# A change to a kernel

A Trainium2 kernel in raw Bass. Each change is traced through the code before it is run; then its result is given, and at the end why.

## The inputs

From the reference program:

~~~python
D_MODEL = 1024
BATCH = 1
SEQ = 256
DEPTH = 1
CHUNK = 64
N_MEM = 256
EPS = 1e-6
ROPE_THETA = 10000.0
RET_HEADS = 4
RET_DK = 64
RET_DV = 128
SWA_HEADS = 4
SWA_KV_HEADS = 2
SWA_DH = 64
SWA_WINDOW = 128
SWA_WIN_CHUNKS = SWA_WINDOW // CHUNK
MEM_HEADS = 4
MEM_DH = 64
N_EXPERTS = 32
TOP_K = 4
D_EXPERT = D_MODEL
SWIGLU_LIMIT = 7.0
SWIGLU_ALPHA = 1.702
MOE_BLOCK = 256
RET_QK_W = RET_HEADS * RET_DK
RET_V_W = RET_HEADS * RET_DV
SWA_Q_W = SWA_HEADS * SWA_DH
SWA_KV_W = SWA_KV_HEADS * SWA_DH
MEM_Q_W = MEM_HEADS * MEM_DH
MEM_KV_W = 2 * MEM_HEADS * MEM_DH
MIX_WIDTH = RET_V_W + SWA_Q_W + MEM_Q_W
IN_SPLITS = (RET_QK_W, RET_QK_W, RET_V_W, RET_V_W, SWA_Q_W, SWA_KV_W, SWA_KV_W, MEM_Q_W)
IN_WIDTH = RET_QK_W * 2 + RET_V_W * 2 + SWA_Q_W + SWA_KV_W * 2 + MEM_Q_W
kernel_name = "hybrid_retention_swa_memory_moe_block"
_drawn_inputs = setup_inputs
def setup_inputs(seed: int = 0) -> dict:
    key = jax.random.key(seed)
    ks = jax.random.split(key, 24)
    f32 = jnp.float32
    nrm = lambda k, shape, s: jax.random.normal(k, shape, f32) * s
    gain = lambda k, shape: 1.0 + 0.02 * jax.random.normal(k, shape, f32)
    x = jax.random.normal(ks[0], (BATCH, SEQ, D_MODEL), f32)
    mem = jax.random.normal(ks[1], (BATCH, N_MEM, D_MODEL), f32)
    offsets = jax.random.randint(ks[2], (BATCH, 1), 0, 64, dtype=jnp.int32) * CHUNK
    positions = (offsets + jnp.arange(SEQ, dtype=jnp.int32)[None, :]).astype(jnp.int32)
    return {
        "x": x,
        "mem": mem,
        "positions": positions,
        "g_mix": gain(ks[3], (DEPTH, D_MODEL)),
        "g_mem": gain(ks[4], (DEPTH, D_MODEL)),
        "w_in": nrm(ks[5], (DEPTH, D_MODEL, IN_WIDTH), D_MODEL ** -0.5),
        "w_mem_kv": nrm(ks[6], (DEPTH, D_MODEL, MEM_KV_W), D_MODEL ** -0.5),
        "swa_q_gain": gain(ks[7], (DEPTH, SWA_DH)),
        "swa_k_gain": gain(ks[8], (DEPTH, SWA_DH)),
        "swa_sinks": nrm(ks[9], (DEPTH, SWA_HEADS), 0.5),
        "mem_q_gain": gain(ks[10], (DEPTH, MEM_DH)),
        "mem_k_gain": gain(ks[11], (DEPTH, MEM_DH)),
        "w_out": nrm(ks[12], (DEPTH, MIX_WIDTH, D_MODEL), MIX_WIDTH ** -0.5),
        "g_ffn": gain(ks[13], (DEPTH, D_MODEL)),
        "w_router": nrm(ks[14], (DEPTH, D_MODEL, N_EXPERTS), D_MODEL ** -0.5),
        "b_router": nrm(ks[15], (DEPTH, N_EXPERTS), 0.01),
        "w_up": nrm(ks[16], (DEPTH, N_EXPERTS, D_MODEL, 2 * D_EXPERT), D_MODEL ** -0.5),
        "b_up": nrm(ks[17], (DEPTH, N_EXPERTS, 2 * D_EXPERT), 0.01),
        "w_down": nrm(ks[18], (DEPTH, N_EXPERTS, D_EXPERT, D_MODEL), D_EXPERT ** -0.5),
        "b_down": nrm(ks[19], (DEPTH, N_EXPERTS, D_MODEL), 0.01),
    }
def setup_inputs(seed=0):
    import zlib
    import numpy as np
    out = dict(_drawn_inputs(seed))
    spreads = {}
    factors = {'g_mem': 7.977,
     'swa_q_gain': 19.191,
     'swa_k_gain': 27.685,
     'swa_sinks': 8.0,
     'mem_q_gain': 6.196,
     'mem_k_gain': 5.577,
     'b_up': 36.727,
     'b_down': 42.49,
     'g_ffn': 4.505,
     'b_router': 7.242}
    for name, (base, spread) in spreads.items():
        noise = np.random.default_rng([zlib.crc32(name.encode()), seed]).standard_normal(out[name].shape)
        drawn = base * np.exp(spread * noise) if base else spread * noise
        out[name] = __import__('jax').numpy.asarray(drawn.astype(out[name].dtype))
    for name, factor in factors.items():
        out[name] = (out[name] * factor).astype(out[name].dtype)
    return out
~~~

## The kernel

This version passes the check below. Parts that the changes do not touch are left out, as marked.

~~~python
from contextlib import ExitStack
import numpy as np
import concourse.bass as bass
from concourse import mybir
P = 128
CHUNK = 64
EPS = 1e-6
ROPE_THETA = 10000.0
RET_HEADS, RET_DV = 4, 128
SWA_HEADS, SWA_KV_HEADS = 4, 2
MEM_HEADS = 4
DH = 64
# ... lines 13 to 19 left out
SLOTS = 64
RING = 12
SLOT_COLS = 4096
# ... lines 23 to 33 left out
CONST_WIDTHS = {"ident": P, "iota": SLOTS, "half": 2, "row": 18, "before": P, "inv": DH // 2, "band": 6, "dist": 3 * P}
# ... lines 35 to 42 left out
ROW_COLS = 0
for _name, _width in ROW_WIDTHS.items():
    ROW_AT[_name] = (ROW_COLS, ROW_COLS + _width)
    ROW_COLS += _width
def shape_constants(n_experts):
# ... lines 48 to 52 left out
    put("ident", np.eye(P))
# ... lines 54 to 65 left out
    put("iota", np.broadcast_to(np.arange(SLOTS), (P, SLOTS)))
    put("before", p[:, None] < p[None, :])
    put("half", np.broadcast_to(np.arange(2), (P, 2)))
    pair = np.arange(18) % (n_experts // 2)
    put("row", p[:, None] % n_experts - 2.0 * pair[None, :])
    return c
def layer_kernel(nc, x, mem, x_turned, mem_turned, positions, w_mq, w_in, w_mem_kv, small_params, w_out_rows, w_router, w_moe, b_up,
                 b_down, constants, out):
    _, S, D = x.shape
    E = w_router.shape[2]
    F = b_up.shape[2] // 2
    TILES = S // P
    KD = D // P
    KF = F // P
    PAIRS = E // 2
    BLOCKS = S // SLOTS
    N = 512
# ... lines 83 to 90 left out
    RESULT_BANKS = (4, 5, 6, 7)
    assert (S, D, F, E) == (256, 1024, 1024, P // 4) and mem.shape[1] == S
    MIX_CHUNKS = 8
    UP_CHUNKS = KD
    DOWN_CHUNKS = KF // 2
    PAIR_CHUNKS = UP_CHUNKS + DOWN_CHUNKS
# ... lines 97 to 103 stand in the diff
    FIRST_PIECES = (0, 1, 2, 4, 6, KD)
    GAIN_COLS = 3 * KD
    FILLING = 8
    with ExitStack() as ctx:
        def sb(name, shape, dt=F32):
            return ctx.enter_context(nc.sbuf_tensor(name, shape, dt))
        def sem(name):
            return ctx.enter_context(nc.semaphore(name))
        psum = ctx.enter_context(nc.psum_tensor("psum", [P, 8, N], F32))
        everything = sb("everything", [P, RING * SLOT_COLS + 7896])
        count_i = everything[0:1, RING * SLOT_COLS + 7895:].bitcast(I32)
        ring = everything[:, 0:RING * SLOT_COLS].rearrange("p (s c) -> p s c", s=RING)
        at = [RING * SLOT_COLS]
# ... lines 117 to 120 left out
        def tiles(a, t=TILES):
            return a.rearrange("p (t n) -> p t n", t=t)
        def taken(slot, *widths):
            at, parts = slot * SLOT_COLS, []
# ... lines 125 to 127 left out
            assert at <= (slot + 1) * SLOT_COLS
# ... lines 129 to 132 left out
        bup_rows = carve(N)
        gatesT = tiles(carve(TILES * P))
        gates = tiles(carve(TILES * E))
        place = tiles(carve(TILES * (BLOCKS * E + 2)))
# ... lines 137 to 140 left out
        back = tiles(carve(TILES * P))
        expert_start = at[0]
        XT_cols, actT_cols, Y, sig = carve(KD * P), carve(KF * P), carve(D), carve(N)
        XT, actT = (a.rearrange("p (k s) -> p k s", k=KD) for a in (XT_cols, actT_cols))
        glu, lin = Y[:, 0:N], Y[:, N:2 * N]
        def borrowed(buffer, *widths):
            at, parts = 0, []
            for n in widths:
                parts.append(buffer[:, at:at + n])
                at += n
            assert at <= buffer.shape[1]
            return parts
        angle, cos2, sin2, cosr, sinr, pos_f = borrowed(XT_cols, 4 * TILES * (DH // 2), *[TILES * DH] * 4, TILES)
        angle = angle.rearrange("p (a t n) -> p a t n", a=4, t=TILES)
        cos2, sin2, cosr, sinr = (tiles(a) for a in (cos2, sin2, cosr, sinr))
        pos_i = pos_f.bitcast(I32)
        wr, param, router = borrowed(actT_cols, KD * E, ROW_COLS, TILES * E * 5 + SLOTS)
        wr = wr.rearrange("p (k e) -> p k e", k=KD)
        logits, chosen, spared, powers, spots = (tiles(router[:, i * TILES * E:(i + 1) * TILES * E]) for i in range(5))
        iota_one = router[:, TILES * E * 5:]
        ones, before, small, late_const = borrowed(Y, P, P, 224, CONST_COLS - EARLY_CONSTS)
        dist = late_const[:, CONST_AT["dist"][0] - EARLY_CONSTS:]
        swa_gain, = borrowed(sig, 6 * DH)
        swa_gain = swa_gain.rearrange("p (h d) -> p h d", h=6)
# ... lines 165 to 167 left out
        w_group = [everything[:, n * SLOT_COLS:(n + 1) * SLOT_COLS] for n in (1, 2, 3, 9)]
        w_mem = everything[:, 10 * SLOT_COLS:11 * SLOT_COLS]
# ... lines 170 to 175 left out
        hT_and_gains = everything[:, 12 * SLOT_COLS - KD * S:12 * SLOT_COLS + GAIN_COLS]
# ... lines 177 to 193 left out
        slots = [ring[:, s, :] for s in range(RING)]
# ... lines 195 to 218 left out
        def parameter(name):
            lo, hi = ROW_AT[name]
            return param[:, lo:hi]
        ident = constant("ident")
# ... lines 223 to 228 left out
        bup_in, bdown_in, out_written = sem("bup_in"), sem("bdown_in"), sem("out_written")
        w_mq_in, w_mem_in = sem("w_mq_in"), sem("w_mem_in")
        w_group_in, w_out_in = [sem(f"w_group_in{n}") for n in range(3)], [sem(f"w_out_in{n}") for n in range(2)]
        two_in = [sem(f"two_in{d}") for d in range(TWOS)]
        odd_in = [sem(f"odd_in{j}") for j in (1, 3, 5, 7, 9)]
        tenth_half_in = sem("tenth_half_in")
        quarters_in = [sem(f"quarter_in{i}") for i in range(4)]
# ... lines 236 to 239 left out
        sums = {n: sem(f"sums_{n}") for n in ("mk", "mq", "swa", "ret")}
# ... lines 241 to 246 left out
        swa_done, swa_qk_ready, sv_ready = sem("swa_done"), sem("swa_qk_ready"), sem("sv_ready")
# ... lines 248 to 269 left out
        sel_first = sem("sel_first")
        sel_ready, gated_ready, whose_ready = sem("sel_ready"), sem("gated_ready"), sem("whose_ready")
        biased, gathered, xt_ready = sem("biased"), sem("gathered"), sem("xt_ready")
        glu_ready, lin1_ready = sem("glu_ready"), sem("lin1_ready")
# ... lines 274 to 280 stand in the diff
        down_half, y_ready, combined, y_added = sem("down_half"), sem("y_ready"), sem("combined"), sem("y_added")
        def pair_used(q):
            return q * PAIR_CHUNKS + (MIX_CHUNKS + PAIR_CHUNKS)
        block = ctx.enter_context(nc.Block())
        def overflowing(eng):
            eng.wait_ge(count_ready, 1)
            return eng.value_load(count_i[0:1, 0:1], min_val=0, max_val=S) > SLOTS
        def further_blocks(eng, pair):
            with eng.Fori(0, BLOCKS - 1) as b:
                with eng.Fori(0, PAIRS) as p:
                    pair(b * PAIRS + p, p)
        def x_piece(i):
            return slice((KD - FIRST_PIECES[i + 1]) * S, (KD - FIRST_PIECES[i]) * S + (0 if i else GAIN_COLS))
        @block.sync
        def _(sp):
            for i, (k0, k1) in enumerate(zip(FIRST_PIECES, FIRST_PIECES[1:])):
                if i > 0:
                    sp.dma_start(hT_and_gains[:, x_piece(i)], x_turned[:, x_piece(i)]).then_inc(xT_in[i], 16)
                part = slice((KD - k1) * N, (KD - k0) * N)
                sp.dma_start(w_group[3][:, part], w_in[3, :, part]).then_inc(swa_w_in[i], 16)
# ... lines 301 to 303 left out
            sp.dma_start(param, small_params).then_inc(params_in, 16)
            sp.dma_start(slots[0][:, 0:2048], w_mq).then_inc(w_mq_in, 16)
# ... lines 306 to 314 left out
            sp.dma_start(wr, w_router[0].rearrange("(k p) e -> p k e", p=P)).then_inc(router_in, 16)
            def two_chunks(idx):
                return w_moe[bass.ds(idx, 1)].rearrange("o r c -> (o r) c")
            def chunk(n):
                return w_moe[n // 2, :, n % 2 * SLOT_COLS:(n % 2 + 1) * SLOT_COLS]
            def first_chunk(j):
                sp.dma_start(slots[j], chunk(j)).then_inc(two_in[j // 2], 16)
# ... lines 322 to 341 left out
            for i, part in enumerate((slice(SLOT_COLS // 2, SLOT_COLS), slice(0, SLOT_COLS // 2))):
# ... lines 343 to 346 left out
                sp.dma_start(slots[LATE_SLOT][:, part], chunk(LATE_SLOT)[:, part]).then_inc(two_in[LATE_SLOT // 2], 16)
            sp.wait_ge(routed, TILES)
            first_chunk(11)
            def wait_used(q, j):
                sp.wait_ge(slot_used, q * PAIR_CHUNKS + (MIX_CHUNKS - PAIR_CHUNKS + j + 1))
            def credit(d):
                for arrived in (odd_in[d],) if d < TWOS - 1 else (tenth_half_in, *quarters_in):
                    sp.sem_inc(arrived, 16)
            def second_pair():
                halves = 1
                for place, j in enumerate(FIRST_ORDER[:SINGLES]):
                    pieces = SECOND_PIECES.get(j, (0, 4))
                    for c0, c1 in zip(pieces, pieces[1:]):
# ... lines 360 to 364 left out
                        part = slice(c0 * SLOT_COLS // 4, c1 * SLOT_COLS // 4)
                        sp.dma_start(slots[j][:, part], chunk(PAIR_CHUNKS + j)[:, part]).then_inc(two_in[j // 2], 16)
                for d in range(SINGLES // 2, TWOS):
                    wait_used(1, 2 * d + 1)
                    sp.dma_start(two_slots[d], two_chunks(TWOS + d)).then_inc(two_in[d], 16)
                for d in range(TWOS):
                    credit(d)
            def pair(q, p, single=0):
                for d in range(TWOS):
                    if d < single:
                        for i, done in enumerate((two_in[d], odd_in[d])):
                            wait_used(q, 2 * d + i)
                            sp.dma_start(slots[2 * d + i], chunk(q * PAIR_CHUNKS + 2 * d + i)).then_inc(done, 16)
                    else:
# ... lines 379 to 384 stand in the diff
                    wait_used(q, i)
                    sp.dma_start(slots[i], chunk(q * PAIR_CHUNKS + i)).then_inc(done, 16)
                for d in range(1, TWOS - 1):
# ... lines 388 to 413 stand in the diff
                        sp.wait_ge(y_added, 2 * n + t + 1)
                        sp.dma_start(out[0, t * P:(t + 1) * P, n * N:(n + 1) * N], xy[:, t, n * N:(n + 1) * N]
                                     ).then_inc(out_written, 16)
            second_pair()
            pair(2, 2, single=3)
            pair(3, 3, single=3)
            with sp.Fori(4, PAIRS - 2) as q:
                pair(q, q)
            pair_before_last()
            last_pair()
            with sp.If(overflowing(sp)):
                further_blocks(sp, lambda r, p: pair(r + PAIRS, p))
# ... lines 426 to 430 left out
        def _(pool):
# ... lines 432 to 438 left out
            def root(name, summed, done, ss, rs, width):
                n = ss.shape[1]
                pool.wait_ge(summed, done)
# ... lines 442 to 460 left out
        def _(act):
            act.dma_start(hT_and_gains[:, x_piece(0)], x_turned[:, x_piece(0)]).then_inc(xT_in[0], 16)
            def row_squares(name, src, ss, arrived, other):
                for t in range(TILES):
                    act.wait_ge(arrived[t], 16)
                    if t > 0:
                        act.wait_ge(squares[name], t)
                    nc.scalar.activation(other, src[:, t], ACT.Square, accum_out=ss[:, t:t + 1]
# ... lines 469 to 472 left out
            for k in range(KD):
                nc.scalar.activation(memT[:, k], memT[:, k], ACT.Copy, scale=norm_gain[:, KD + k:KD + k + 1]
# ... lines 475 to 490 left out
            for t in range(TILES):
# ... lines 492 to 494 left out
                nc.scalar.activation(mv[:, t], psum[:, 5 + t, 256:512], ACT.Copy, scale=rs_mem[:, t:t + 1]
                                     ).then_inc(mv_ready, 1)
            for t in range(TILES):
# ... lines 498 to 500 left out
                nc.scalar.activation(sv[:, t], psum[:, t, 384:512], ACT.Copy, scale=rs_x[:, t:t + 1]
                                     ).then_inc(sv_ready, 1)
            def take_rv(t):
                act.wait_ge(rv_done, t + 1)
                nc.scalar.activation(rv[:, t], psum[:, RV_BANKS[t]], ACT.Copy, scale=rs_x[:, t:t + 1]
                                     ).then_inc(rv_ready, 1)
            take_rv(0)
            for n, (dst, b) in enumerate(((mkT, 5), (mqT, 6), (sqT, 0))):
                act.wait_ge(turnedA, n + 1)
                nc.scalar.activation(dst, psum[:, b].rearrange("p (g n) -> p g n", g=2), ACT.Copy
                                     ).then_inc(turnsA_ready, 1)
            act.wait_ge(turnedA, 4)
            nc.scalar.activation(skT, psum[:, 1, 0:256], ACT.Copy).then_inc(turnsA_ready, 1)
# ... lines 514 to 525 left out
            for n, (dst, b) in enumerate(((rqT, 2), (rkT, 7))):
                act.wait_ge(turnedB, n + 1)
                nc.scalar.activation(dst, psum[:, b].rearrange("p (g n) -> p g n", g=2), ACT.Copy
                                     ).then_inc(turnsB_ready, 1)
            for h in range(SWA_HEADS):
                act.wait_ge(swa_max_ready, h + 1)
                for t, (lo, hi) in enumerate(((0, P), (P, 3 * P))):
# ... lines 533 to 538 left out
            for h in range(MEM_HEADS):
                act.wait_ge(memP_turned, h + 1)
                nc.scalar.activation(memPT[:, h], psum[:, HEAD_BANKS[h]].rearrange("p (b n) -> p b n", b=2), ACT.Copy
                                     ).then_inc(memPT_ready, 1)
            for t in range(TILES):
                act.wait_ge(ret_read, t + 1)
                nc.scalar.activation(tmpA[:, t * N:(t + 1) * N], psum[:, RET_O_BANKS[t]], ACT.Square
                                     ).then_inc(squares["ret"], 1)
            for h in range(SWA_HEADS):
                act.wait_ge(swaP_turned, h + 1)
                nc.scalar.activation(swaPT[:, h], psum[:, HEAD_BANKS[h], 0:3 * P], ACT.Copy).then_inc(swaPT_ready, 1)
            act.wait_ge(mem_read, 1)
            nc.scalar.activation(catT[:, 6:8], psum[:, 3].rearrange("p (g n) -> p g n", g=2), ACT.Copy
                                 ).then_inc(cat_mem, 1)
            for n in range(4):
                act.dma_start(bup_rows[n * E:(n + 1) * E, :], b_up[0, :, n * N:(n + 1) * N]).then_inc(bup_in, 16)
            act.wait_ge(swa_read, 1)
            nc.scalar.activation(catT[:, 4:6], psum[:, 4].rearrange("p (g n) -> p g n", g=2), ACT.Copy
                                 ).then_inc(cat_swa, 1)
            for t in range(TILES):
# ... lines 559 to 567 stand in the diff
                if n == 1:
                    act.wait_ge(squares["ffn"], t + 1)
                spare = XT_cols[:, t * N:(t + 1) * N]
                nc.scalar.activation(spare, xy[:, t, n * N:(n + 1) * N], ACT.Square, accum_out=ss_half[:, c:c + 1]
                                     ).then_inc(squares["ffn"], 1)
            square_half(0)
            square_half(1)
            for t in range(TILES):
                square_half(2 + t)
                act.wait_ge(top_ready, t + 1)
                nc.scalar.activation(powers[:, t], logits[:, t], ACT.Exp, bias=top_neg[:, t:t + 1])
# ... lines 579 to 587 stand in the diff
                    if i == 0:
# ... lines 589 to 594 stand in the diff
                                         ).then_inc(actT_ready, 1)
# ... lines 596 to 601 stand in the diff
                    for lo, hi, ready in parts:
# ... lines 603 to 609 stand in the diff
        @block.vector
        def _(dve):
            V = nc.vector
            count = [0]
# ... lines 614 to 617 left out
            def turned_gain(dst, src, gain0, k0, kn, n):
                g = norm_gain[:, gain0 + k0:gain0 + k0 + kn].unsqueeze(2).to_broadcast([P, kn, n])
                return V.tensor_tensor(dst, src.rearrange("p (k n) -> p k n", k=kn), g, ALU.mult)
            for i, k in enumerate(reversed(range(KD))):
# ... lines 622 to 634 left out
            for part in (TWO_PI_HI, TWO_PI_MID, TWO_PI_LO):
                step(V.scalar_tensor_tensor(out=angle[:, 0:2], in0=turns[:], scalar=-part, in1=angle[:, 0:2],
# ... lines 637 to 648 left out
            for t in range(TILES):
                V.tensor_scalar(cosr[:, t], cos2[:, t], rs_x[:, t:t + 1], None, ALU.mult)
                last = V.tensor_scalar(sinr[:, t], sin2[:, t], rs_x[:, t:t + 1], None, ALU.mult)
            last.then_inc(rotation_ready, 1)
# ... lines 653 to 658 left out
            def head_sums(name, src, ss, done, n):
                dve.wait_ge(squares[name], done)
                V.tensor_reduce(ss, heads(src, n), AX_X, ALU.add).then_inc(sums[name], 1)
            def normed(dst, src, rs, row_rs, n):
                step(V.tensor_scalar(rs, rs, row_rs, None, ALU.mult))
                return V.tensor_tensor(heads(dst, n), heads(src, n), per_head(rs, n), ALU.mult)
# ... lines 665 to 677 left out
            def rotate(dst, src, swapped, cos, sin, n):
                src, dst, swapped = heads(src, n), heads(dst, n), heads(swapped, n)
                for lo, hi in ((0, 32), (32, 64)):
                    last = V.tensor_tensor(swapped[:, :, lo:hi], src[:, :, 32 - lo:64 - lo],
                                           over_heads(sin[:, lo:hi], n), ALU.mult)
                step(last)
                step(V.tensor_tensor(dst, src, over_heads(cos, n), ALU.mult))
# ... lines 685 to 688 left out
            for t in range(TILES):
# ... lines 690 to 698 left out
                rotate(sqk[:, t], sqk[:, t], rope_s[:, t], cos2[:, t], sin2[:, t], 6).then_inc(swa_qk_ready, 1)
# ... lines 700 to 738 left out
            for h in range(SWA_HEADS):
# ... lines 740 to 743 left out
                for t, (lo, hi) in enumerate(((0, P), (P, 3 * P))):
# ... lines 745 to 754 left out
            def add_mixed(c):
# ... lines 756 to 758 left out
                for lo, hi, ready in parts:
                    part = xy[:, t, n * N + lo:n * N + hi]
                    V.tensor_tensor(part, psum[:, MIXED_BANKS[c], lo:hi], part, ALU.add).then_inc(ready, 1)
# ... lines 762 to 793 left out
            def place_and_select(t):
# ... lines 795 to 797 left out
                for e in range(2):
                    last = V.tensor_scalar(sel[:, t, e * SLOTS:(e + 1) * SLOTS], iota_one, spots[:, t, e:e + 1],
                                           rs_ffn[:, t:t + 1], ALU.is_equal, ALU.mult)
                last.then_inc((sel_first, sel_ready)[t], 1)
# ... lines 802 to 817 left out
            def build_sel(q):
                for t in range(TILES):
                    for e in range(2):
                        last = V.tensor_scalar(sel[:, t, e * SLOTS:(e + 1) * SLOTS], constant("iota"),
                                               place[:, t, bass.ds(2 * q + e, 1)], rs_ffn[:, t:t + 1],
                                               ALU.is_equal, ALU.mult)
                last.then_inc(sel_ready, 1)
            def build_gated(q, p):
                for t in range(TILES):
                    for e in range(2):
                        last = V.tensor_scalar(gated[:, t, e * SLOTS:(e + 1) * SLOTS], constant("iota"),
                                               place[:, t, bass.ds(2 * q + e, 1)], gates[:, t, bass.ds(2 * p + e, 1)],
                                               ALU.is_equal, ALU.mult)
                last.then_inc(gated_ready, 1)
# ... lines 832 to 834 left out
            for b in range(BLOCKS):
                last = V.tensor_scalar(place[:, :, b * E:(b + 1) * E], spots, -1.0 - b * SLOTS, None, ALU.add)
# ... lines 837 to 845 left out
            def pair(q, p, first=False):
                if not first:
                    for i in range(2):
                        take_gathered(q, i)
                build_sel(q + 1)
                if not first:
                    dve.wait_ge(back_ready, q)
                build_gated(q, p)
                for i in range(2):
                    dve.wait_ge(up_done, 4 * q + (2 * i + 1))
                    V.tensor_scalar(glu, psum[:, i], LIMIT, None, ALU.min).then_inc(glu_ready, 1)
                    dve.wait_ge(up_done, 4 * q + (2 * i + 2))
                    V.tensor_scalar(lin, psum[:, 2 + i], LIMIT, -LIMIT, ALU.min, ALU.max).then_inc(up_read, 1)
                    dve.wait_ge(up_read, 2 * q + (i + 1))
                    V.scalar_tensor_tensor(out=lin, in0=lin, scalar=1.0, in1=glu, op0=ALU.add, op1=ALU.mult
                                           ).then_inc(lin1_ready, 1)
                    dve.wait_ge(lin1_ready, 2 * q + (i + 1))
                    dve.wait_ge(sig_ready, 2 * q + (i + 1))
                    V.tensor_tensor(sig, lin, sig, ALU.mult).then_inc(act_ready, 1)
                    if i == 0:
                        dve.wait_ge(act_ready, 2 * q + 1)
                        dve.wait_ge(biased, q + 1)
                        build_whose(p + 1)
            def add_result(done):
                for c in range(4):
                    n, t = c // 2, c % 2
                    dve.wait_ge(combined, done - 3 + c)
                    part = xy[:, t, n * N:(n + 1) * N]
                    V.tensor_tensor(part, psum[:, RESULT_BANKS[c]], part, ALU.add).then_inc(y_added, 1)
# ... lines 875 to 883 left out
        def _(pe):
            def turn(dst, src):
                n = src.shape[0]
                return pe.transpose(dst, src, ident[0:n, 0:n])
# ... lines 888 to 913 left out
            def project(n, t, b, done, steps=range(KD), used=0):
# ... lines 915 to 920 left out
                if k == KD - 1:
                    mm.then_inc(done, 1)
# ... lines 923 to 926 left out
            def turn_heads(src, b, groups, done):
# ... lines 928 to 931 left out
                mm.then_inc(done, 1)
# ... lines 933 to 937 left out
            pe.wait_ge(swa_qk_ready, 2)
# ... lines 939 to 1015 left out
            for h in range(SWA_HEADS):
                pe.wait_ge(swaP_ready, 2 * h + 2)
                pe.wait_ge(memPT_ready, h + 1)
                for c in range(3):
                    mm = turn(psum[:, HEAD_BANKS[h], c * P:(c + 1) * P], swaP[:, h, c * P:(c + 1) * P])
                mm.then_inc(swaP_turned, 1)
            for g in range(2):
                pe.wait_ge(swaPT_ready, 2 * g + 2)
                for c, (t, b) in enumerate(((0, 0), (1, 0), (1, 1))):
                    for r in range(2):
                        h = 2 * g + r
                        first = g * 256 + t * P
                        mm = pe.matmul(psum[r * DH:(r + 1) * DH, 4, first:first + P], sv[:, b, g * DH:(g + 1) * DH],
# ... lines 1029 to 1042 left out
            def turn_h2(c):
# ... lines 1044 to 1048 left out
                for k in range(4):
                    first = (4 * i + k) * P
# ... lines 1051 to 1053 left out
                    mm = turn(psum[:, bank, col * P:(col + 1) * P], xy[:, t, first:first + P])
                    if k == 0 and c in (1, 3):
                        mm.then_inc(slot_used, 1)
                    elif c == 3 and k == 1:
                        mm.then_inc(h2_half, 1)
                mm.then_inc(h2_turned, 1)
            def route(t, steps=range(KD)):
                for k in steps:
                    if t == 1 and k == 4:
                        pe.wait_ge(h2T_half, 1)
                    elif k % 4 == 0 or (t == 1 and k == 6):
                        pe.wait_ge(h2T_ready, 2 * (k // 4) + t + 1)
                    mm = pe.matmul(psum[:, ROUTE_BANKS[t], 0:E], hT[:, k, t * P:(t + 1) * P], wr[:, k],
# ... lines 1067 to 1069 left out
            def count(t):
                pe.wait_ge(chosen_ready, t + 1)
                here = psum[:, ROUTE_BANKS[t], 64:64 + E]
# ... lines 1073 to 1080 left out
            for t in range(TILES):
                pe.wait_ge(ret_gated, t + 1)
                for h in range(RET_HEADS):
                    c = t * N + h * P
                    mm = turn(psum[:, 5 + t, h * P:(h + 1) * P], tmpB[:, c:c + P])
# ... lines 1086 to 1105 left out
            def bias(p, banks, start=False):
                for n in banks:
                    rows = slice(n * E, (n + 1) * E)
                    mm = pe.matmul(psum[:, n], whose[rows, :], bup_rows[rows, :], start=start, stop=False,
                                   skip_group_check=True)
# ... lines 1111 to 1120 left out
            def gather_first(t, ks):
                pe.wait_ge((sel_first, sel_ready)[t], 1)
                for k in ks:
                    c = (k % 4) * P
                    mm = pe.matmul(psum[:, FIRST_GATHER_BANKS[k // 4], c:c + P], xy[:, t, k * P:(k + 1) * P], sel[:, t],
                                   start=t == 0 and k == ks[0], stop=t == 1, skip_group_check=True)
# ... lines 1127 to 1132 left out
            bias(0, (0, 2), start=True)
            gather_first(1, range(KD // 2))
            pe.matmul(psum[:, 4, 256:256 + E], ones, chosen[:, 0], start=True, stop=False)
            pe.matmul(psum[:, 4, 256:256 + E], ones, chosen[:, 1], start=False, stop=True).then_inc(counted, 1)
# ... lines 1137 to 1161 stand in the diff
                    mm = turn(psum[:, TURN_BANKS[i], k * P:(k + 1) * P], sig[:, k * P:(k + 1) * P])
                mm.then_inc(act_turned, 1)
            def wait_chunk(q, j, first):
                if first:
                    if j % 2 == 0:
                        pe.wait_ge(two_in[j // 2], 48 if j == LATE_SLOT else 32)
                elif j % 2 == 0:
# ... lines 1169 to 1175 stand in the diff
                    if first and j == 0:
                        pe.wait_ge(xt_first, 1)
                    elif not first and j == 0:
                        pe.wait_ge(up_read, 2 * q)
                        gather(q, range(KD // 2))
                        pe.wait_ge(y_ready, 2 * q)
                        pe.wait_ge(xt_ready, 2 * q + 1)
                    elif first and j == 1:
                        pe.wait_ge(xt_ready, 1)
# ... lines 1185 to 1194 stand in the diff
                        bias(p, (0, 2))
                    elif j == (UP_CHUNKS - 1 if first else half + 1):
                        bias(p, (1, 3)).then_inc(biased, 1)
                    if j == (UP_CHUNKS - 1 if first else half + 2):
                        pe.wait_ge(gated_ready, q + 1)
                        pe.wait_ge(up_read, 2 * q + 1)
                        turn(psum[:, BACK_BANK, 0:P], gated[:, 0])
                        turn(psum[:, BACK_BANK, P:2 * P], gated[:, 1]).then_inc(gated_turned, 1)
                    if j == UP_CHUNKS - 1:
                        turn_act(q, 0)
                    wait_chunk(q, j, first)
                    weights = [slots[j][:, k * 2 * F:(k + 1) * 2 * F] for k in range(2)]
                    last = j % half == half - 1
                    for i in range(2):
                        k = 2 * (j % half) + i
                        for part in range(2):
                            bank = j // half + 2 * part
                            for e in range(2):
                                r = e * SLOTS
                                column = (2 * part + e) * N
                                mm = pe.matmul(psum[r:r + SLOTS, bank], XT[:, k, r:r + SLOTS],
                                               weights[i][:, column:column + N],
                                               start=k == 0 and not (first and j < half),
                                               stop=k == KD - 1, skip_group_check=True)
                                if place > 0 and order[place - 1] == half - 1 and i + part + e == 0:
                                    mm.then_inc(slot_used, 1)
                            if first and j == 0 and i + part == 0:
                                mm.then_inc(half_used, 1)
                            if last and i == 1:
                                mm.then_inc(up_done, 1)
                        if first and i == 0 and j in SECOND_PIECES:
                            mm.then_inc(half_used, 1)
                        if first and i == 0 and j == half + 1:
                            gather_first(0, range(KD // 2, KD))
# ... lines 1229 to 1236 stand in the diff
                for i in range(DOWN_CHUNKS):
                    if i == 1:
                        turn_act(q, 1)
                    if i % 2 == 0:
                        pe.wait_ge(actT_ready, 2 * q + (i // 2 + 1))
                    last = i == DOWN_CHUNKS - 1
                    slot = slots[UP_CHUNKS + i]
                    wait_chunk(q, UP_CHUNKS + i, first)
                    for n in range(2):
# ... lines 1246 to 1253 stand in the diff
                                r = e * SLOTS
                                column = ((2 * n + k) * 2 + e) * N
                                mm = pe.matmul(psum[r:r + SLOTS, DOWN_BANKS[n]], actT[:, 2 * i + k, r:r + SLOTS],
                                               slot[:, column:column + N],
                                               start=i == 0 and k == 0, stop=last and k == 1)
                                if i + k + n + e == 0:
                                    mm.then_inc(slot_used, 1)
# ... lines 1261 to 1280 stand in the diff
    k, n = w.shape[0] // P, w.shape[1]
    return w.reshape(k, P, n).transpose(1, 0, 2).reshape(P, k * n)
def up_chunks(w):
    e, d, n = w.shape
# ... lines 1285 to 1297 left out
def kernel(**inputs):
# ... lines 1299 to 1305 left out
    arrays = {
# ... lines 1307 to 1310 left out
        "w_mem_kv": by_rows(a["w_mem_kv"][0]), "small_params": np.broadcast_to(np.concatenate(params, 1), (P, ROW_COLS)),
        "w_out": np.stack([by_rows(a["w_out"][0, :, n * 512:(n + 1) * 512]) for n in range(2)]),
        "w_router": a["w_router"], "w_moe": in_order(up_chunks(a["w_up"][0]), down_chunks(a["w_down"][0])), "b_up": a["b_up"],
        "b_down": a["b_down"],
# ... lines 1315 to 1323 left out
~~~

## The check

Each version is built for the chip and then run in the instruction-level simulator with its race detector on. The run must end, and the outputs must be finite and agree with the reference within bounds. A version can fail by a data race, a semaphore race, a deadlock, NaN or inf, wrong values, a read of memory that it has not written, or a refusal by the build. The simulator fills memory that was never written with NaN and refuses most reads of bytes that still belong to an earlier tile.

## Change 1, to the kernel above

~~~diff
--- before.py
+++ after.py
@@ -97,7 +97,7 @@
     TWOS = PAIR_CHUNKS // 2
     assert RING == PAIR_CHUNKS
     FIRST_ORDER = (0, 1, 4, 5, 2, 3, 6, 7, 8, 9, 10, 11)
-    SECOND_PIECES = {0: (0, 1, 2, 4), 1: (0, 2, 4), 4: (0, 2, 4), 5: (0, 2, 4)}
+    SECOND_PIECES = {}
     SINGLES, LATE_SLOT = 10, 10
     TWO_LOADS = [int(sum(1 + (j == LATE_SLOT) + (len(SECOND_PIECES[j]) - 1 if j in SECOND_PIECES else 1 if j < SINGLES else 0.5)
                          for j in (2 * d, 2 * d + 1))) for d in range(TWOS)]
@@ -274,7 +274,7 @@
         sig_ready, act_ready = sem("sig_ready"), sem("act_ready")
         up_done = sem("up_done")
         up_read = sem("up_read")
-        gatesT_ready = sem("gatesT_ready")
+        gatesT_ready, bdown_used = sem("gatesT_ready"), sem("bdown_used")
         gated_turned, back_ready = sem("gated_turned"), sem("back_ready")
         act_turned, actT_ready = sem("act_turned"), sem("actT_ready")
         y_half = sem("y_half")
@@ -379,6 +379,13 @@
                         wait_used(q, 2 * d + 1)
                         sp.dma_start(two_slots[d], two_chunks(p * TWOS + d)).then_inc(two_in[d], 16)
                         credit(d)
+            def last_two(q):
+                for j, arrived in ((PAIR_CHUNKS - 2, (two_in[TWOS - 1], tenth_half_in)), (PAIR_CHUNKS - 1, quarters_in)):
+                    wait_used(q, j)
+                    size = SLOT_COLS // len(arrived)
+                    for k, done in enumerate(arrived):
+                        part = slice(k * size, (k + 1) * size)
+                        sp.dma_start(slots[j][:, part], chunk(q * PAIR_CHUNKS + j)[:, part]).then_inc(done, 16)
             def pair_before_last():
                 q = PAIRS - 2
                 for i, done in enumerate((two_in[0], odd_in[0])):
@@ -388,26 +395,13 @@
                     wait_used(q, 2 * d + 1)
                     sp.dma_start(two_slots[d], two_chunks(q * TWOS + d)).then_inc(two_in[d], 16)
                     credit(d)
-                for j, done in ((PAIR_CHUNKS - 2, two_in[TWOS - 1]), (PAIR_CHUNKS - 1, quarters_in[0])):
-                    wait_used(q, j)
-                    sp.dma_start(slots[j], chunk(q * PAIR_CHUNKS + j)).then_inc(done, 16)
-                for arrived in (tenth_half_in, *quarters_in[1:]):
-                    sp.sem_inc(arrived, 16)
+                last_two(q)
             def last_pair():
                 q = PAIRS - 1
-                for j in range(PAIR_CHUNKS):
+                for j in range(PAIR_CHUNKS - 2):
                     wait_used(q, j)
-                    src = chunk(q * PAIR_CHUNKS + j)
-                    if j == PAIR_CHUNKS - 2:
-                        arrived = two_in[j // 2], tenth_half_in
-                    elif j == PAIR_CHUNKS - 1:
-                        arrived = quarters_in
-                    else:
-                        arrived = (odd_in if j % 2 else two_in)[j // 2],
-                    size = SLOT_COLS // len(arrived)
-                    for k, done in enumerate(arrived):
-                        part = slice(k * size, (k + 1) * size)
-                        sp.dma_start(slots[j][:, part], src[:, part]).then_inc(done, 16)
+                    sp.dma_start(slots[j], chunk(q * PAIR_CHUNKS + j)).then_inc((odd_in if j % 2 else two_in)[j // 2], 16)
+                last_two(q)
             def store_result():
                 for n in range(2):
                     for t in range(TILES):
@@ -559,9 +553,6 @@
                 act.wait_ge(ret_turned, t + 1)
                 nc.scalar.activation(catT[:, 0:4, t * P:(t + 1) * P], psum[:, 5 + t].rearrange("p (h n) -> p h n", h=4),
                                      ACT.Copy).then_inc(cat_ret, 1)
-            act.wait_ge(swa_qk_ready, TILES)
-            for n in range(2):
-                act.dma_start(sig[n * E:(n + 1) * E, :], b_down[0, :, n * N:(n + 1) * N]).then_inc(bdown_in, 16)
             def square_half(c):
                 n, t = c // 2, c % 2
                 act.wait_ge(x2_ready, c + 1)
@@ -579,9 +570,9 @@
                 nc.scalar.activation(top_g[:, t], top_v[:, t, 0:TOP_K], ACT.Exp, bias=top_neg[:, t:t + 1],
                                      accum_out=top_sum[:, t:t + 1]).then_inc(top_exp, 1)
             act.wait_ge(gates_turned, 1)
-            nc.scalar.activation(gatesT[0:2 * E], psum[0:2 * E, 4, 0:256].rearrange("p (t n) -> p t n", t=TILES), ACT.Copy
+            nc.scalar.activation(gatesT[0:E], psum[0:E, 4, 0:256].rearrange("p (t n) -> p t n", t=TILES), ACT.Copy
                                  ).then_inc(gatesT_ready, 1)
-            def pair(q):
+            def pair(q, bdown=False):
                 for i in range(2):
                     act.wait_ge(glu_ready, 2 * q + (i + 1))
                     nc.scalar.activation(sig, glu, ACT.Sigmoid, scale=ALPHA).then_inc(sig_ready, 1)
@@ -589,6 +580,9 @@
                         act.wait_ge(gated_turned, q + 1)
                         nc.scalar.activation(back, psum[:, BACK_BANK, 0:256].rearrange("p (t n) -> p t n", t=TILES), ACT.Copy
                                              ).then_inc(back_ready, 1)
+                    elif bdown:
+                        act.wait_ge(act_ready, 2 * q + 2)
+                        act.dma_start(Y[0:E, :], b_down[0]).then_inc(bdown_in, 16)
                     act.wait_ge(act_turned, 2 * q + (i + 1))
                     nc.scalar.activation(actT[:, 4 * i:4 * i + 4],
                                          psum[:, TURN_BANKS[i]].rearrange("p (k s) -> p k s", k=4), ACT.Copy
@@ -596,6 +590,8 @@
                 for n in range(2):
                     if n == 0:
                         act.wait_ge(down_half, q + 1)
+                        if bdown:
+                            act.wait_ge(bdown_used, 1)
                     else:
                         act.wait_ge(slot_used, pair_used(q))
                     parts = ((0, N // 2, y_half), (N // 2, N, y_ready)) if n == 1 else ((0, N, y_ready),)
@@ -603,7 +599,8 @@
                         nc.scalar.activation(Y[:, n * N + lo:n * N + hi], psum[:, DOWN_BANKS[n], lo:hi], ACT.Copy
                                              ).then_inc(ready, 1)
             pair(0)
-            with act.Fori(1, PAIRS) as q:
+            pair(1, bdown=True)
+            with act.Fori(2, PAIRS) as q:
                 pair(q)
             with act.If(overflowing(act)):
                 further_blocks(act, lambda r, p: pair(r + PAIRS))
@@ -1137,25 +1134,25 @@
             def turn_gates():
                 pe.wait_ge(count_ready, 1)
                 pe.wait_ge(gates_ready, TILES)
-                for n in range(2):
-                    for t in range(TILES):
-                        mm = pe.matmul(psum[n * E:(n + 1) * E, 4, t * P:(t + 1) * P], gates[:, t], ident, start=True, stop=True)
+                for t in range(TILES):
+                    mm = turn(psum[0:E, 4, t * P:(t + 1) * P], gates[:, t])
                 mm.then_inc(gates_turned, 1)
-            def combine(q, cs=range(4)):
+            def combine(q, cs=range(4), start=False):
                 pe.wait_ge(back_ready, q + 1)
                 for c in cs:
                     n, t = c // 2, c % 2
                     pe.wait_ge(y_ready, 2 * q + (n + 1))
-                    pe.matmul(psum[:, RESULT_BANKS[c]], back[:, t], Y[:, n * N:(n + 1) * N], start=False, stop=False,
+                    pe.matmul(psum[:, RESULT_BANKS[c]], back[:, t], Y[:, n * N:(n + 1) * N], start=start, stop=False,
                               skip_group_check=True).then_inc(combined, 1)
-            def begin_result():
+            def combine_bdown(cs):
                 pe.wait_ge(gatesT_ready, 1)
-                pe.wait_ge(bdown_in, 16 * 2)
-                for t in range(TILES):
-                    for n in range(2):
-                        rows = slice(n * E, (n + 1) * E)
-                        pe.matmul(psum[:, RESULT_BANKS[2 * n + t]], gatesT[rows, t], sig[rows, :], start=True, stop=False,
-                                  skip_group_check=True)
+                pe.wait_ge(bdown_in, 16)
+                for c in cs:
+                    n, t = c // 2, c % 2
+                    mm = pe.matmul(psum[:, RESULT_BANKS[c]], gatesT[0:E, t], Y[0:E, n * N:(n + 1) * N], start=False, stop=False,
+                                   skip_group_check=True)
+                if c == 3:
+                    mm.then_inc(bdown_used, 1)
             def turn_act(q, i):
                 pe.wait_ge(act_ready, 2 * q + (i + 1))
                 for k in range(4):
@@ -1169,7 +1166,7 @@
                     pe.wait_ge(two_in[j // 2], q * 16 + 16 * (TWO_LOADS[j // 2] - 1))
                 elif j < PAIR_CHUNKS - 1:
                     pe.wait_ge(odd_in[j // 2], q * 16)
-            def pair(q, p, first=False, own=False):
+            def pair(q, p, first=False, second=False, own=False):
                 half = UP_CHUNKS // 2
                 order = FIRST_ORDER[:UP_CHUNKS] if first else range(UP_CHUNKS)
                 for place, j in enumerate(order):
@@ -1185,10 +1182,10 @@
                     elif j == 1:
                         gather(q, range(KD // 2, KD))
                         if not own:
-                            combine(q - 1, (2,))
+                            combine(q - 1, (2,), start=second)
                     elif j == 2:
                         if not first and not own:
-                            combine(q - 1, (3,))
+                            combine(q - 1, (3,), start=second)
                         pe.wait_ge(xt_ready, 2 * q + 2)
                     if j == half - 1 and not first:
                         pe.wait_ge(whose_ready, q + 1)
@@ -1229,8 +1226,6 @@
                             gather_first(1, range(KD // 2, KD))
                         elif first and i == 0 and j == 2:
                             turn_gates()
-                        elif first and i == 0 and j == half - 1:
-                            begin_result()
                     if not last:
                         mm.then_inc(slot_used, 1)
                 pe.wait_ge(back_ready, q + 1)
@@ -1246,8 +1241,6 @@
                         if not first and i == DOWN_CHUNKS - 2 and n == 1:
                             pe.wait_ge(tenth_half_in, q * 16)
                         for k in range(2):
-                            if last and (n, k) == (1, 1):
-                                combine(q, (0, 1))
                             if last and not first:
                                 pe.wait_ge(quarters_in[2 * n + k], q * 16)
                             for e in range(2):
@@ -1261,20 +1254,22 @@
                             if last and k == 1 and n == 0:
                                 mm.then_inc(down_half, 1)
                     mm.then_inc(slot_used, 1)
-                if own:
-                    combine(q, (2, 3))
+                    if second and i == DOWN_CHUNKS - 2:
+                        combine_bdown(range(4))
+                combine(q, range(4) if own else (0, 1), start=first)
             pair(0, 0, first=True)
-            pair(1, 1)
+            pair(1, 1, second=True)
             overflow = overflowing(pe)
             with pe.Fori(2, PAIRS) as q:
                 pair(q, q)
-            pe.wait_ge(y_half, PAIRS)
-            pe.matmul(psum[:, RESULT_BANKS[2], 0:N // 2], back[:, 0], Y[:, N:N + N // 2], start=False, stop=False,
-                      skip_group_check=True)
-            pe.wait_ge(y_ready, 2 * PAIRS)
-            pe.matmul(psum[:, RESULT_BANKS[2], N // 2:N], back[:, 0], Y[:, N + N // 2:2 * N], start=False, stop=False,
-                      skip_group_check=True).then_inc(combined, 1)
-            combine(PAIRS - 1, (3,))
+            for part, half_ready, enough in ((0, y_half, PAIRS), (1, y_ready, 2 * PAIRS)):
+                c = part * (N // 2)
+                pe.wait_ge(half_ready, enough)
+                for t in range(TILES):
+                    mm = pe.matmul(psum[:, RESULT_BANKS[2 + t], c:c + N // 2], back[:, t], Y[:, N + c:N + c + N // 2],
+                                   start=False, stop=False, skip_group_check=True)
+                    if part == 1:
+                        mm.then_inc(combined, 1)
             with pe.If(overflow):
                 further_blocks(pe, lambda r, p: pair(r + PAIRS, p, own=True))
 def by_rows(w):
~~~

### Trace

1. The diff, hunk by hunk.
- `SECOND_PIECES = {}`: changes `TWO_LOADS`, the pieces in `second_pair`, and the `half_used` increments.
- New semaphore `bdown_used`.
- `last_two(q)`: halves of slot 10 on `two_in[5]` and `tenth_half_in`, quarters of slot 11 on `quarters_in`, for pairs 14 and 15.
- ACT: the wait on `swa_qk_ready` and the two `b_down` DMAs into `sig` are removed.
- ACT: `gatesT[0:E]` is copied from `psum[0:E, 4, 0:256]`.
- ACT `pair(1, bdown=True)`: DMA of `b_down[0]` into `Y[0:E, :]` and a wait on `bdown_used`. The Fori starts at 2.
- PE: `turn_gates` by transpose, `combine(start=)`, and `combine_bdown` in place of `begin_result`.
- PE: `combine(q, (0, 1))` moves after the down loop, and the tail is split by column halves over both t.

2. Do the counts on `two_in` still fit? With the empty dict, each d < 5 gives 2 + 2 = 4. For d = 5, slot 10 gives 1 + 1 + 0.5 and slot 11 gives 1 + 0.5, again 4. At q = 1 the PE waits for 16 + 48 = 64. Slots 0 and 1 bring 2 first loads and 2 second loads, so 64. For d = 5 there are two late halves, `first_chunk(11)` and one double load, so 64. At q = 2 the wait is 80 with one more load. `odd_in` has its credit of 16 at q = 1. The counts hold.

3. What does `second_pair` wait on now? The wait lines 360 to 364 are left out. Slots 2, 3 and 6 to 9 already took the default `(0, 4)`, so that path exists, and slots 0, 1, 4 and 5 join it. On the PE, `slot_used` rises in `FIRST_ORDER`: 0, 1, 4, 5, 2 by `if not last`, slot 3 at the first matmul of the next place, and slot 7 at the first down matmul. `half_used` still rises once at j = 0. Fewer pieces leave fewer waits on it, and no printed line waits for it exactly. Nothing printed breaks.

4. Pairs 14 and 15. `pair_before_last` gives 16 to `two_in[0]` and `odd_in[0]`, then 16 plus a credit for d = 1 to 4. `last_two(14)` gives 16 each to `two_in[5]`, `tenth_half_in` and the four quarters. The PE at q = 14 waits `tenth_half_in` 224 and `quarters_in` 224, and 14 increments of 16 (q = 1 to 14) reach that. `last_pair` covers j = 0 to 9 with one semaphore each, then `last_two(15)` brings 240. Do the pieces match the readers? The half [0, 2048) holds columns `((2*n+k)*2+e)*N` for n = 0, and quarter 2n+k is 1024 wide. Each is waited on before its read, and each load follows `wait_used(q, j)`.

5. The removed wait on `swa_qk_ready`: does ACT's next work rest on it? `square_half` writes `XT_cols`, where `cos2` and `sin2` lived. The PE waits `swa_qk_ready` 2 before turning the heads, and ACT earlier waited `turnedA` 3 and 4, besides `x2_ready`. The order is kept by that chain. `sig` held `swa_gain`, read by DVE. ACT first writes `sig` after `glu_ready` 1, from a later DVE instruction. No remaining line reads `b_down` from `sig`.

6. `turn_gates`: `gates[:, t]` is [128, 32] fp32, the identity is 128x128 and the destination is [32, 128] in fp32 PSUM. The shapes fit a transpose. Bank 4 also held the counts at 256:288, but `count_ready` is waited on first. The ACT copy reads exactly the 32 written partitions.

7. Where does each result bank start? Up matmuls use banks 0 to 3. Results use 4 to 7.
- Pair 0 ends with `combine(0, (0, 1), start=True)`, which writes all 128 partitions and 512 columns of banks 4 and 5.
- Pair 1 does `combine(0, (2,), start=True)` at j = 1 and `(3,)` at j = 2, writing banks 6 and 7.
- `combine_bdown` follows i = 2 of pair 1's down loop, after all four starts, with `start=False`.
- `combine(1, (0, 1))` has `first=False`, and in the Fori `second=False`, so every later one accumulates.

The Trainium skill's page "PSUM — Partial Sum Buffer" says the starting matmul clears the bits of its whole bank and later ones add where bits are set. Each bank has one start, before any addend that must stay. Does the bank 4 start overtake ACT's read of the gates? ACT copies them before its `pair(0)`, and the PE has waited `back_ready` 1, so no.

8. The DMA into `Y[0:32, 0:1024]`. Who still uses `Y` (glu, lin) in pair 1? ACT waits `act_ready` 4, which DVE raises on `tensor_tensor(sig, lin, sig)` for i = 1, after waits on `lin1_ready` 4 and `sig_ready` 4. That finishes the last read of glu by both engines and of lin. The PE's reads of `Y` for pair 0 end at j = 2, before `up_done` 5, which DVE awaited. The shape [32, 1024] matches `b_down[0]`. One DMA gives 16 and the PE waits 16, the full completion count that the skill's DMA page asks for.

9. Can ACT overwrite `Y` too early? At n = 0 of pair 1 it waits `down_half` 2 and `bdown_used` 1, the latter on the last bias matmul (c = 3). The n = 1 copy comes later on the same queue. DVE's next glu write needs `up_done` 9, after the PE's `y_ready` 4.

10. Is there a cycle? ACT issues the DMA before `act_turned` 4. The PE does `turn_act(1, 1)` at i = 1, needs `actT_ready` 4 at i = 2, which ACT can give, then waits `bdown_in` 16, already under way, and `gatesT_ready` 1, given before pair 0. ACT's `bdown_used` wait comes after that, and the PE's last chunk needs nothing from it. No cycle appears.

11. The moved combine: after the loop the PE waits `y_ready` 2q + 1, which ACT gives after `down_half`. The final `slot_used` rises before that, so ACT's `pair_used(q)` = 12q + 20 is met. It reads `Y[:, 0:N]` while ACT writes `Y[:, N:]`, which is disjoint. `back` is rewritten only after the next `gated_turned`, later on the PE. In the overflow path `range(4)` waits `y_ready` 2q + 2, also met.

12. The tail: `combined` stands at 62 after pair 15. Part 0 waits `y_half` 16 and writes columns 0:256 of banks 6 and 7 with no increment. Part 1 waits `y_ready` 32 and gives 63 for bank 6, then 64 for bank 7. `add_result` waits 61 to 64 for c = 0 to 3, if called with 64 (its call is left out). DVE reads bank 6 while the PE writes bank 7, different banks.

13. The bias term: K = 32, `gatesT[0:E, t]` against `Y[0:E, n*N:(n+1)*N]` into `RESULT_BANKS[2n+t]`. Both operands start at partition 0, and each bias element is added once.

14. Weighing: no printed line gives a fault. The riskiest new access is the `b_down` DMA into `Y`, closed before by `act.wait_ge(act_ready, 2 * q + 2)` and after by `act.wait_ge(bdown_used, 1)`. The left-out waits of `second_pair` are the remaining doubt. The forecast is a pass.

Verdict before the run: it passes the check (chance of passing: 93 in 100).

### Result

The version passed the check.

## Why change 1 passed

A near version failed with a data race:

~~~text
PsumBankConflict: PSUM bank conflict (core 0): PE WRITE(psum) and the earlier PE WRITE(psum) both use PSUM bank 4, partitions 0-31, and nothing orders them: the earlier instruction is PE instruction #394 and engine PE is only synchronized with PE instructions through #377. PSUM collision: two Tensor Engine matmuls from different row tiles (stationary operands at SBUF partitions 0 and 32, tiling mode 32x128) write the same PSUM bank quadrant (partitions 0-127 and 0-127) without ordering. The PE array runs different row tiles of one tiling mode concurrently; on trn2 this is NRT error 1004 (PSUM_COLLISION) at 4 or more fp32 columns per matmul and silently wrong sums at 1-2 columns.
[cut]
~~~

From that version to this one (the hunks that bear on the fault; 10 others are left out):

~~~diff
--- before.py
+++ after.py
@@ -155,7 +155,5 @@
         cos2, sin2, cosr, sinr = (tiles(a) for a in (cos2, sin2, cosr, sinr))
         pos_i = pos_f.bitcast(I32)
-        wr, param = borrowed(actT_cols[:, 0:3 * KF * P // 4], KD * E, ROW_COLS)
-        bdown_quarters = actT_cols[:, 3 * KF * P // 4:]
-        router, = borrowed(sig, TILES * E * 5 + SLOTS)
+        wr, param, router = borrowed(actT_cols, KD * E, ROW_COLS, TILES * E * 5 + SLOTS)
         wr = wr.rearrange("p (k e) -> p k e", k=KD)
         logits, chosen, spared, powers, spots = (tiles(router[:, i * TILES * E:(i + 1) * TILES * E]) for i in range(5))
@@ -562,6 +554,4 @@
                 nc.scalar.activation(catT[:, 0:4, t * P:(t + 1) * P], psum[:, 5 + t].rearrange("p (h n) -> p h n", h=4),
                                      ACT.Copy).then_inc(cat_ret, 1)
-            for n in range(4):
-                act.dma_start(bdown_quarters[n * E:(n + 1) * E, :], b_down[0, :, n * N // 2:(n + 1) * N // 2]).then_inc(bdown_in, 16)
             def square_half(c):
                 n, t = c // 2, c % 2
@@ -581,7 +571,7 @@
                                      accum_out=top_sum[:, t:t + 1]).then_inc(top_exp, 1)
             act.wait_ge(gates_turned, 1)
-            nc.scalar.activation(gatesT, psum[:, 4, 0:256].rearrange("p (t n) -> p t n", t=TILES), ACT.Copy
+            nc.scalar.activation(gatesT[0:E], psum[0:E, 4, 0:256].rearrange("p (t n) -> p t n", t=TILES), ACT.Copy
                                  ).then_inc(gatesT_ready, 1)
-            def pair(q):
+            def pair(q, bdown=False):
                 for i in range(2):
                     act.wait_ge(glu_ready, 2 * q + (i + 1))
@@ -591,4 +581,7 @@
                         nc.scalar.activation(back, psum[:, BACK_BANK, 0:256].rearrange("p (t n) -> p t n", t=TILES), ACT.Copy
                                              ).then_inc(back_ready, 1)
+                    elif bdown:
+                        act.wait_ge(act_ready, 2 * q + 2)
+                        act.dma_start(Y[0:E, :], b_down[0]).then_inc(bdown_in, 16)
                     act.wait_ge(act_turned, 2 * q + (i + 1))
                     nc.scalar.activation(actT[:, 4 * i:4 * i + 4],
@@ -1139,23 +1135,23 @@
                 pe.wait_ge(count_ready, 1)
                 pe.wait_ge(gates_ready, TILES)
-                for n in range(4):
-                    for t in range(TILES):
-                        mm = pe.matmul(psum[n * E:(n + 1) * E, 4, t * P:(t + 1) * P], gates[:, t], ident, start=True, stop=True)
+                for t in range(TILES):
+                    mm = turn(psum[0:E, 4, t * P:(t + 1) * P], gates[:, t])
                 mm.then_inc(gates_turned, 1)
-            def combine(q, cs=range(4)):
+            def combine(q, cs=range(4), start=False):
                 pe.wait_ge(back_ready, q + 1)
                 for c in cs:
                     n, t = c // 2, c % 2
                     pe.wait_ge(y_ready, 2 * q + (n + 1))
-                    pe.matmul(psum[:, RESULT_BANKS[c]], back[:, t], Y[:, n * N:(n + 1) * N], start=False, stop=False,
+                    pe.matmul(psum[:, RESULT_BANKS[c]], back[:, t], Y[:, n * N:(n + 1) * N], start=start, stop=False,
                               skip_group_check=True).then_inc(combined, 1)
-            def begin_result():
+            def combine_bdown(cs):
                 pe.wait_ge(gatesT_ready, 1)
-                pe.wait_ge(bdown_in, 16 * 4)
-                for t in range(TILES):
-                    for n in range(4):
-                        rows, c = slice(n * E, (n + 1) * E), n % 2 * (N // 2)
-                        pe.matmul(psum[:, RESULT_BANKS[n // 2 * 2 + t], c:c + N // 2], gatesT[rows, t], bdown_quarters[rows, :],
-                                  start=n % 2 == 0, stop=False, skip_group_check=True)
+                pe.wait_ge(bdown_in, 16)
+                for c in cs:
+                    n, t = c // 2, c % 2
+                    mm = pe.matmul(psum[:, RESULT_BANKS[c]], gatesT[0:E, t], Y[0:E, n * N:(n + 1) * N], start=False, stop=False,
+                                   skip_group_check=True)
+                if c == 3:
+                    mm.then_inc(bdown_used, 1)
             def turn_act(q, i):
                 pe.wait_ge(act_ready, 2 * q + (i + 1))
@@ -1236,6 +1232,4 @@
                 for i in range(DOWN_CHUNKS):
                     if i == 1:
-                        if first:
-                            begin_result()
                         turn_act(q, 1)
                     if i % 2 == 0:
~~~

The bias term is the weak place: a K = 32 matmul occupies only one row tile of the array. `combine_bdown` takes both operands from one place, `gatesT[0:E, t]` and `Y[0:E, n * N:(n + 1) * N]`. So all four matmuls run on the row tile at partition 0, each into its own `RESULT_BANKS[c]` over the full 512 columns. The printed `combine` matmuls into those banks contract over all 128 partitions and are not row tiles of the 32x128 mode.

The near version held `b_down` in four quarters. Its `begin_result` used `rows = slice(n * E, (n + 1) * E)` and `psum[:, RESULT_BANKS[n // 2 * 2 + t], c:c + N // 2]`. At t = 0, n = 0 (rows 0-31, columns 0:256) and n = 1 (rows 32-63, columns 256:512) both wrote bank 4 with no wait between. That fits the message's bank 4 and its stationary operands at partitions 0 and 32; the message numbers only the earlier instruction (#394), but in `begin_result` no other pair of row tiles writes bank 4.

The rule is in the message and on the Trainium skill's PSUM page: two row tiles may not write one bank × quadrant at once, and disjoint columns do not help. The kernel before the change was protected by `RESULT_BANKS[2 * n + t]`, which gave row tile 0 banks 4 and 5, and row tile 32 banks 6 and 7. On a chip: not run.

The trace in hindsight. The forecast was right. Step 13 holds the deciding fact, "Both operands start at partition 0", but uses it only for shape and counting each bias element once. No step asks whether different row tiles meet in one bank, and step 14 names the DMA into `Y` as the riskiest access, so the main risk was closed without being seen.

Step 3's list of slots released by `if not last` is incomplete: slot 6 belongs to it. The recounts hold: 64 on `two_in`, 224 and 240 on the last chunks, `up_done` 5 and 9, `combined` 62 then 64.

Steps 3 and 12 rested on left-out lines (the waits in `second_pair`, the call of `add_result`). The pass settles both for the simulator.

To carry over. When a change repacks operands of a matmul with K = 32, list for each one its start partition and its PSUM bank. Matmuls from different row tiles of one tiling mode that write one bank × quadrant need different banks or an ordering, even when their columns are disjoint.
